# A change to a kernel

A Trainium2 kernel in raw Bass. Each change is traced through the code before it is run; then its result is given, and at the end why.

## The inputs

From the reference program:

~~~python
D_MODEL = 1024
BATCH = 1
SEQ = 1024
DEPTH = 1
CHUNK = 64
NORM_EPS = 1e-6
HG_HEADS = 4
HG_DK = 128
HG_DV = 128
HG_KEY = HG_HEADS * HG_DK
HG_VAL = HG_HEADS * HG_DV
GLA_HEADS = 4
GLA_DK = 64
GLA_DV = 128
GLA_KEY = GLA_HEADS * GLA_DK
GLA_VAL = GLA_HEADS * GLA_DV
GLA_RANK = 16
GLA_TAU = 16.0
ML_HEADS = 4
ML_DK = 64
ML_DV = 128
ML_KEY = ML_HEADS * ML_DK
ML_VAL = ML_HEADS * ML_DV
CONV_K = 4
D_MIX = HG_VAL + GLA_VAL + ML_VAL
SEGMENTS = (
    ("hg_q", HG_KEY), ("hg_f", HG_KEY), ("hg_i", HG_VAL), ("hg_z", HG_VAL),
    ("gla_q", GLA_KEY), ("gla_k", GLA_KEY), ("gla_v", GLA_VAL), ("gla_a", GLA_RANK), ("gla_z", GLA_VAL),
    ("ml_q", ML_KEY), ("ml_k", ML_KEY), ("ml_v", ML_VAL), ("ml_i", ML_HEADS), ("ml_f", ML_HEADS),
    ("ml_o", ML_VAL), ("ml_z", ML_VAL),
)
N_IN = (3 * HG_KEY + HG_VAL) - HG_KEY + HG_VAL + (2 * GLA_KEY + 2 * GLA_VAL + GLA_RANK) + (2 * ML_KEY + 3 * ML_VAL + 2 * ML_HEADS)
_first_inputs = first_inputs
RET_HEADS = 4
def setup_inputs(seed=0):
    out = dict(first_inputs(seed))
    for name, value in second_inputs(seed + 1).items():
        if name != "x":
            out[name + "_2"] = value
    for name, value in third_inputs(seed + 2).items():
        if name != "x":
            out[name + "_3"] = value
    return out
def setup_inputs(seed=0):
    import zlib
    import numpy as np
    out = dict(_drawn_inputs(seed))
    spreads = {}
    factors = {}
    for name, (base, spread) in spreads.items():
        noise = np.random.default_rng([zlib.crc32(name.encode()), seed]).standard_normal(out[name].shape)
        drawn = base * np.exp(spread * noise) if base else spread * noise
        out[name] = jnp.asarray(drawn.astype(out[name].dtype))
    for name, factor in factors.items():
        out[name] = (out[name] * factor).astype(out[name].dtype)
    return out
~~~

## The kernel

This version passes the check below. Parts that the changes do not touch are left out, as marked.

~~~python
import itertools
from contextlib import ExitStack
import numpy as np
import concourse.bass as bass
from concourse import mybir
from concourse.alu_op_type import AluOpType as ALU
ACT = mybir.ActivationFunctionType
F32 = mybir.dt.float32
F32R = mybir.dt.float32r
U32 = mybir.dt.uint32
P = 128
T = 1024
D = 1024
KD = D // P
C = 128
NCH = T // C
# ... lines 17 to 20 left out
    at, out = 0, {}
# ... lines 22 to 34 left out
    def __init__(self, eng, sem, base=0):
        self.eng, self.sem, self.base, self.k = eng, sem, base, 0
# ... lines 37 to 70 left out
    def sb(self, name, shape, dt=F32):
        return aligned_tensor(self.nc, self.ctx, f"{self.name}_{name}", shape, dt, self.side)
    def sem(self, name):
        self.sems.append(self.nc.alloc_semaphore(f"{self.name}_{name}"))
        return self.sems[-1]
# ... lines 76 to 85 left out
def pair(core, n):
    return core.ps[:, n * T:(n + 1) * T]
class TokenScales:
    def __init__(self, core, st, g1, g2, x, parked, park, room=None):
        self.core, self.g1, self.g2, self.x, self.parked, self.park = core, g1, g2, x, parked, park
# ... lines 91 to 104 left out
        core = self.core
# ... lines 106 to 143 left out
        var, step = self.var, Chain(dve, self.var_step)
# ... lines 145 to 153 left out
    def __init__(self, core, st, g1, g2, x, parked, park, room=None):
        self.core, self.g1, self.g2, self.x, self.parked, self.park = core, g1, g2, x, parked, park
# ... lines 156 to 160 left out
        self.scale = pair(core, 3)
# ... lines 162 to 164 left out
        core = self.core
# ... lines 166 to 178 left out
        for half in range(2):
# ... lines 180 to 191 left out
        for half in range(2):
# ... lines 193 to 207 left out
        for half in range(2):
# ... lines 209 to 213 left out
def norm_behind_border(core, name, x, halves, stream, out, parked=None, loads=()):
# ... lines 215 to 219 left out
        scale = pair(core, 3)
# ... lines 221 to 279 left out
def norm_and_first_tile(core, name, x, halves, stream, out, parked=None, loads=(), park=None):
# ... lines 281 to 285 left out
        scale = pair(core, 1)
# ... lines 287 to 338 left out
        self.core, self.x, self.gain, self.diag, self.scale = core, x, gain, diag, pair(core, 2)
# ... lines 340 to 344 left out
        for half in range(2):
# ... lines 346 to 419 left out
    def load(self, sp, k, u=0, per=0):
# ... lines 421 to 423 left out
        at = (u * per + k) * P if fixed else sp.snap(u * (per * P) + k * P)
# ... lines 425 to 427 left out
        s, at = k % self.RING, self.slot(k)
# ... lines 429 to 440 left out
        at = self.slot(k)
# ... lines 442 to 457 left out
        for half, k in sorted(order, key=lambda at: at[1]) if arriving else order:
# ... lines 459 to 481 left out
        for n, (half, ky, t, w, y, start, stop) in enumerate(
                self.passes(self.slot(k), halves, nk, part, y_cut is not None)):
# ... lines 484 to 492 left out
        for n, (part, (half, ky, t, w, y, start, stop)) in enumerate(todo):
# ... lines 494 to 506 left out
        for n, (half, ky, t, w, y, start, stop) in enumerate(self.passes(self.slot(k), halves, arriving=True)):
# ... lines 508 to 514 left out
        for at, _, t, w, y, start, stop in self.passes(self.slot(k), halves):
# ... lines 516 to 520 left out
        for n, (half, ky, t, w, y, start, stop) in enumerate(
                self.passes(self.slot(k), halves or (self.y_hi, self.y_lo), arriving=arriving)):
# ... lines 523 to 543 left out
    def __init__(self, core, st, stream, pair_n, base, before, kinds, places, ring=2):
        self.core, self.stream, self.out, self.slots = core, stream, pair(core, pair_n), 2 * ring
        self.n, self.first, self.per = len(kinds), base + before, before + len(kinds)
        self.kinds, self.places = kinds, places
        self.sb = st.sb("fill_out", [P, 2 * ring, 512])
# ... lines 549 to 564 left out
        i, half, s = n // 2, n % 2, n % self.slots
# ... lines 566 to 573 left out
        at = act.snap(u * (stride * P) + first * P)
# ... lines 575 to 592 left out
        rows = [sg[:, 0, :], sg[:, 1, :], first_other[:, 0, :], first_other[:, 1, :]]
# ... lines 594 to 607 left out
        scale = pair(core, 3)
# ... lines 609 to 862 left out
        self.shifted, self.exped, self.step = st.sem("lb_shifted"), st.sem("lb_exped"), st.sem("lb_step")
# ... lines 864 to 870 left out
    def finish(self, dve):
        step = Chain(dve, self.step)
        dve.wait_ge(self.exped, 1)
        step(dve.reciprocal(self.one[:, :], self.e[:, :]))
        step(dve.tensor_tensor(self.e[:, :], self.e[:, :], self.one[:, :], ALU.mult))
        step(dve.tensor_tensor(self.lb, self.e[:, :], self.e[:, :], ALU.subtract))
        step(dve.tensor_scalar(self.om, self.lb, -1.0, 1.0, ALU.mult, ALU.add))
class Gates:
    H = 4
    def __init__(self, core, st, stream, w_a2, gl, rows_dram, room, scratch):
        self.core, self.stream, self.w_a2, self.gl, self.rows_dram = core, stream, w_a2, gl, rows_dram
        H = self.H
        self.b, self.ip, self.ke, self.m = (room[0:H, n, :] for n in range(4))
        held, ks, self.wa2 = scratch
        self.lf, self.mag, self.lam, self.aT = held[0:H, 0, :], held[0:H, 1, :], held[0:H, 1, :], ks[64:80, 1, :]
# ... lines 886 to 903 left out
        core, step = self.core, Chain(act, self.act_step)
# ... lines 905 to 907 left out
        step(act.activation(self.mag, self.mag, ACT.Exp, scale=-1.0))
        act.activation(self.mag, self.mag, ACT.Ln, bias=1.0).then_inc(self.softened, 1)
# ... lines 910 to 914 left out
    def finish(self, act, exped, stored):
        act.activation(self.eb, self.b, ACT.Exp)
        act.activation(self.m, self.m, ACT.Exp, scale=-1.0)
        act.activation(self.ke, self.ke, ACT.Exp).then_inc(exped, 1)
        act.wait_ge(exped, 1)
        for n, r in enumerate((self.b, self.ip, self.ke, self.m, self.eb)):
            act.dma_start(self.rows_dram[n * self.H:(n + 1) * self.H, :], r).then_inc(stored, 16)
    def read_out(self, dve, freed):
        core, gl, H = self.core, self.gl, self.H
        step = Chain(dve, self.dve_step)
# ... lines 925 to 941 left out
        gl, H = self.gl, self.H
        step = Chain(dve, self.dve_step, 2)
# ... lines 944 to 960 left out
def hg_branch(core, stream, d, gl, half_mask, fill_kinds, fill_places, parts, ahead, y, room):
    ahead, next_in, next_loaded = ahead
    units, order = 4, ["f", "q", "v", "z"]
# ... lines 964 to 969 left out
    with Stage(core.nc, "hg") as st:
# ... lines 971 to 975 left out
        att, state = st.sb("att", [P, T]), st.sb("state", [P, NCH, P])
# ... lines 977 to 982 left out
        A, B = [pair(core, 0), pair(core, 1)], pair(core, 2)
# ... lines 984 to 1202 left out
def gla_branch(core, stream, base, source, gl, half_mask, fill_kinds, fill_places, parts, ahead, y, gates):
    units, nsub, NE = 2, 2, LEVELS + 1
# ... lines 1205 to 1208 left out
    with Stage(core.nc, "gla") as st:
# ... lines 1210 to 1212 left out
        q, k, att, b = inputs_now[:, 0, :], inputs_now[:, 1, :], inputs_now[:, 2:4, :], st.sb("b", [P, T])
        v = st.sb("v", [P, NCH, nsub, P])
        ex, qs, ks = st.sb("ex", [P, 2, T]), st.sb("qs", [P, 2, T]), st.sb("ks", [P, 2, T])
        state = st.sb("state", [P, NCH, P])
# ... lines 1217 to 1221 left out
        A, B = [pair(core, 0), pair(core, 1)], pair(core, 2)
# ... lines 1223 to 1247 left out
        def _(pe):
            for u in range(units):
# ... lines 1250 to 1301 left out
                for c in range(1, NCH):
                    cs = slice(c * C, c * C + C)
                    for sub in range(nsub):
                        ins = pe.matmul(A[sub][:, cs], state[rows(sub), c, :], q[rows(sub), cs], start=False, stop=True,
                                        skip_group_check=True)
# ... lines 1307 to 1362 left out
        def _(dve):
# ... lines 1364 to 1387 left out
            with dve.Fori(0, units) as u:
# ... lines 1389 to 1393 left out
                decay = flat(gl[:, bass.ds(u, 1), :])
# ... lines 1395 to 1437 left out
def mlstm_branch(core, stream, base, source, rows_dram, x_park, y, x, y_ml):
    units, nsub, H = 2, 2, 4
# ... lines 1440 to 1443 left out
    with Stage(core.nc, "ml") as st:
# ... lines 1445 to 1447 left out
        cols = st.sb("cols", [P, NCH * 4 * H])
# ... lines 1449 to 1452 left out
        brep, qdec, att = st.sb("brep", [P, nsub, T]), st.sb("qdec", [P, T]), st.sb("att", [P, nsub, T])
        state, diag = st.sb("state", [P, NCH, P]), st.sb("diag", [P, NCH, C])
# ... lines 1455 to 1463 left out
        A, B, F = [pair(core, 0), pair(core, 1)], pair(core, 2), pair(core, 3)
# ... lines 1465 to 1517 left out
        def _(pe):
# ... lines 1519 to 1529 left out
            for u in range(units):
# ... lines 1531 to 1564 left out
                for sub in range(nsub):
                    for c in range(NCH):
                        cs, n = slice(c * C, c * C + C), sub * 512 + c
                        pe.matmul(A[sub][:, cs], v[:, c, sub, :], att[:, sub, cs], start=first_in_bank(c), stop=True,
                                  skip_group_check=True)
                        pe.matmul(B[:, n:n + 1], att[:, sub, cs], core.ones[:, 0:1], start=(c == 0), stop=True,
                                  skip_group_check=True)
                for c in range(1, NCH):
                    cs = slice(c * C, c * C + C)
                    for sub in range(nsub):
                        pe.matmul(A[sub][:, cs], state[rows(sub), c, :], q[rows(sub), cs], start=False, stop=True,
                                  skip_group_check=True)
                    for sub in range(nsub):
                        r, n = rows(sub), sub * 512 + c
                        ins = pe.matmul(B[:, n:n + 1], q[r, cs], nstate[r, c:c + 1], start=False, stop=True,
                                        skip_group_check=True)
# ... lines 1581 to 1639 left out
        def _(dve):
# ... lines 1641 to 1646 left out
            for u in range(units):
# ... lines 1648 to 1675 left out
                    dve.scalar_tensor_tensor(a, chunks(A[sub]), 64 ** -0.5, a, ALU.mult, ALU.mult).then_inc(S["att_ready"], 1)
# ... lines 1677 to 1700 left out
                raw = B.rearrange("p (h x) -> p h x", h=nsub)[:, :, 0:NCH]
# ... lines 1702 to 1786 left out
def block_1(core, d):
    AHEAD = 8
    with Stage(core.nc, "b1") as st:
# ... lines 1790 to 1792 left out
        with Stage(core.nc, "vd") as s2:
# ... lines 1794 to 1796 left out
            kinds = [(ACT.Identity, ("gla_qk", 0, 1)), (ACT.Identity, ("gla_v", 0, 1)), (ACT.Silu, ("gla_z", 0, 1)),
# ... lines 1798 to 1802 left out
            kinds = [(f, (c, n, 2)) for c, f in (("ml_v", ACT.Identity), ("ml_o", ACT.Sigmoid), ("ml_z", ACT.Silu))
# ... lines 1804 to 1843 left out
    for h, half, quarter in itertools.product(range(RH), range(2), range(4)):
        rows = i["w_in_2"][0].reshape(4, 2, P, -1)[quarter]
        at = SEG2["v"][0] + h * RDV
# ... lines 1847 to 1860 left out
def retention_branch(core, stream, d):
    order = ["q0", "q1", "k0", "k1"] + ["v0", "v1", "v2", "v3"] * 2 + ["g0", "g1", "g2", "g3"]
    nt, kept, units, NV = len(order), len(order) - 4, RH, RDV // P
    with Stage(core.nc, "ret") as st:
# ... lines 1865 to 1869 left out
        att, v_mean = st.sb("att", [P, T]), st.sb("v_mean", [P, NCH])
# ... lines 1871 to 1878 left out
        A, B = pair(core, 0), [pair(core, 2), pair(core, 3)]
# ... lines 1880 to 2063 left out
def convolution_and_projections(core, stream, first_tile, uT, conv_park, o_dram, gates, mixed, x_park, gain, border, following):
# ... lines 2065 to 2069 left out
    with Stage(core.nc, "conv") as st:
# ... lines 2071 to 2331 left out
        def _(dve):
# ... lines 2333 to 2412 left out
            for k in range(KD):
                if k == 0:
                    add(KD + 5)
                dve.wait_ge(activated, k + 1)
# ... lines 2417 to 2462 left out
SBW, SSH, RWW = 512, 16, 512
# ... lines 2464 to 2473 left out
    rw, sb = [tile("lo", 0)], []
# ... lines 2475 to 2477 left out
        sb += [tile(n, 2 * u + s) for s in range(2) for n in ("xs", "z")] + [tile("g_ssd", 2 * u + s) for s in range(2)]
# ... lines 2479 to 2481 left out
def columns_3(i):
    cw, cb, mu = i["conv_w_3"][0], i["conv_b_3"][0], i["rw_mu_3"][0]
# ... lines 2484 to 2494 left out
    rw, sb, ssd = (in_tiles(i["w_in_3"][0], t) for t in tile_order_3())
# ... lines 2496 to 2506 left out
def stick_breaking_branch(core, stream, base, y, shared, sb_park, xz_park, gate_park, y_park):
    units, nt, NB = 4, 4, NCH
# ... lines 2509 to 2511 left out
    with Stage(core.nc, "sb") as st:
# ... lines 2513 to 2516 left out
        soft, keep, later, att = (core.xT[:, n:n + 2, :] for n in (0, 2, 4, 6))
# ... lines 2518 to 2568 left out
        def _(pe):
            def out(u, m):
                lo = first_key(m)
                pe.wait_ge(S["diag_ready"], u * NS + (2 * m + 2))
                for sub in range(2):
                    ins = pe.matmul(O[rows(sub), lo:lo + C], v[:, NB - 1 - m, rows(sub)], diag[:, sub, :],
                                    start=(lo + C) % 512 == 0, stop=True, skip_group_check=True)
                    if m == 0:
                        ins.then_inc(S["out_done"], 1)
                pieces = spans(lo + C)
                for n, (a, b) in enumerate(pieces):
                    for sub in range(2):
                        ins = pe.matmul(O[rows(sub), a:b], v[:, NB - 1 - m, rows(sub)], att[:, sub, a:b],
                                        start=False, stop=True, skip_group_check=True)
                        if n == len(pieces) - 1:
                            ins.then_inc(S["out_done"], 1)
            def add_to(sub, mat, src, pieces):
                for a, b in pieces:
                    ins = pe.matmul(Z[sub][:, a:b], minus[:, mat, :], src[:, sub, a:b], start=False, stop=True,
                                    skip_group_check=True)
# ... lines 2589 to 2641 left out
        def _(act):
# ... lines 2643 to 2647 left out
            with act.Fori(0, units) as u:
                step = Chain(act, S["act_step"], u * (NS + NB))
                kept = 0
                for m in range(NB):
# ... lines 2652 to 2670 left out
                    for sub in range(2):
                        act.wait_ge(S["sum_done"], u * NS + (2 * m + sub + 1))
                        if m:
                            act.wait_ge(S["out_done"], u * NS + (2 * m + sub - 1))
                        act.activation(att[:, sub, lo:T], Z[sub][:, lo:T], ACT.Exp).then_inc(S["att_expd"], 1)
# ... lines 2676 to 2687 left out
        def _(dve):
            dve.memset(diag[:, :, :], 0.0).then_inc(S["unit_free"], 1)
            with dve.Fori(0, units) as u:
# ... lines 2691 to 2733 left out
                dve.wait_ge(S["out_done"], u * NS + NS)
                dve.wait_ge(y_loaded, 16 * units)
                yo = flat(y[:, bass.ds(u, 1), :])
# ... lines 2737 to 2748 stand in the diff
             "exped", "turned", "prod_done", "b_turned", "b_kept", "dve_step", "act_step", "stored"))
        a_head = core.col("a_head", 0)[0:H, :]
        x_pre, ct_raw, raw = flat(room[:, 0:2, :])[:, 0:3 + T], room[:, 2, :], room[:, 4:8, :]
# ... lines 2752 to 2755 left out
        def _(sp):
# ... lines 2757 to 2759 left out
            for k in range(4):
                sp.dma_start(raw[:, k, :], y_park[k * P:(k + 1) * P, :]).then_inc(raw_loaded, 16)
            sp.wait_ge(exped, 1)
            sp.dma_start(rows_dram[0:H, :], cs[:, :]).then_inc(stored, 16)
            sp.dma_start(rows_dram[H:2 * H, :], ec[:, :]).then_inc(stored, 16)
            sp.wait_ge(stored, 32)
            crep, erep, c_loaded, e_loaded = decay_rows
            for sub in range(2):
                sp.dma_start(crep[:, sub, :], rows_dram[sub:sub + 1, :].to_broadcast([P, T])).then_inc(c_loaded, 16)
            for sub in range(2):
                sp.dma_start(erep[groups[sub], :], rows_dram[H + sub:H + sub + 1, :].to_broadcast([64, T])).then_inc(e_loaded, 16)
# ... lines 2771 to 2773 left out
                stream.cut_tile(pool, base + stream.RING - 1 + n)
        @block.tensor
        def _(pe):
# ... lines 2777 to 2786 stand in the diff
                s = slice(c * C, c * C + C)
                ins = pe.transpose(pair(core, 0)[:, s], bt[:, s], core.ident[:, :])
            ins.then_inc(b_turned, 1)
            pe.wait_ge(activated, 2)
# ... lines 2791 to 2796 left out
        def _(act):
            step = Chain(act, act_step)
            act.activation(a_head, core.col("a_log", 0)[0:H, :], ACT.Exp).then_inc(a_ready, 1)
            act.wait_ge(mag_ready, 1)
            step(act.activation(mag[:, :], mag[:, :], ACT.Exp, scale=-1.0))
            act.activation(mag[:, :], mag[:, :], ACT.Ln, bias=1.0).then_inc(softened, 1)
            act.wait_ge(stream.done, 4 * (base + 2))
# ... lines 2804 to 2810 stand in the diff
            act.activation(pre[:, 1, 3:3 + T], pair(core, 2), ACT.Copy).then_inc(evacuated, 1)
            act.wait_ge(x_done, 1)
            act.activation(xs[:, 0, :], xs[:, 0, :], ACT.Silu, bias=core.col("ssd_cb", 0))
            act.wait_ge(b_turned, 1)
            act.activation(btok[:, :, :], chunks(pair(core, 0)), ACT.Copy).then_inc(b_kept, 1)
            act.wait_ge(conv_done, 2)
            bias = core.col("ssd_cb", KD + 1)
            for g, r in enumerate(groups):
                ins = act.activation(ct[r, g, :], ct_raw[r, :], ACT.Silu, bias=bias[r, :])
            ins.then_inc(activated, 1)
            for g, r in enumerate(groups):
                act.activation(ct[groups[1 - g], g, :], ct_raw[r, :], ACT.Silu, bias=bias[r, :])
            act.wait_ge(raw_loaded, 64)
            for k in range(4):
                act.activation(o_hi[:, k, :], raw[:, k, :], ACT.Copy)
# ... lines 2826 to 2831 stand in the diff
            step(dve.tensor_scalar(dt_raw[:, :], pair(core, 0)[0:H, :], core.col("dt_bias", 0)[0:H, :], None, ALU.add))
            dve.scalar_tensor_tensor(mag[:, :], dt_raw[:, :], -1.0, dt_raw[:, :], ALU.mult, ALU.max).then_inc(mag_ready, 1)
            dve.wait_ge(softened, 1)
            step(dve.scalar_tensor_tensor(dt[:, :], dt_raw[:, :], 0.0, mag[:, :], ALU.max, ALU.add))
            dve.wait_ge(a_ready, 1)
            step(dve.tensor_scalar(dt_raw[:, :], dt[:, :], a_head, -1.0, ALU.mult, ALU.mult))
            for c in range(NCH):
                s = slice(c * C, c * C + C)
                ins = dve.tensor_tensor_scan(cs[:, s], dt_raw[:, s], dt_raw[:, s], 0.0, ALU.add, ALU.bypass)
            step(ins)
            last = chunks(cs[:, :])[:, :, C - 1:C].to_broadcast([H, NCH, C])
            dve.tensor_tensor(chunks(de[:, :]), last, chunks(cs[:, :]), ALU.subtract).then_inc(cs_ready, 1)
            step(dve.memset(pre[:, :, 0:3], 0.0))
            for n, dst in enumerate((bt, ct_raw)):
                dve.wait_ge(evacuated, n + 1)
                step(dve.tensor_scalar(dst[:, :], pre[:, n, 0:T], core.col("ssd_cw0", KD + n), None, ALU.mult))
                for j in range(1, 4):
                    ins = dve.scalar_tensor_tensor(dst[:, :], pre[:, n, j:j + T], core.col(f"ssd_cw{j}", KD + n),
# ... lines 2850 to 2852 left out
                ins.then_inc(conv_done, 1)
                if n == 0:
                    dve.wait_ge(x_loaded, 16)
                    x, taps = xs[:, 0, :], Chain(dve, x_step)
                    taps(dve.tensor_scalar(x, x_pre[:, 0:T], core.col("ssd_cw0", 0), None, ALU.mult))
                    for j in range(1, 4):
                        ins = dve.scalar_tensor_tensor(x, x_pre[:, j:j + T], core.col(f"ssd_cw{j}", 0), x, ALU.mult, ALU.add)
                        if j < 3:
# ... lines 2861 to 2869 stand in the diff
                                  per_chunk(core.tri[:, :]), ALU.mult)
def ssd_branch(core, stream, base, xz_park, rows_dram, cols, ct, btok, cb, decay_rows, xs, y_hi, y, sums, y_park, gate_park, out_park):
    units, H = 8, SSH
    colv = cols[:, :].rearrange("p (n c h) -> p n c h", n=3, c=NCH)
    with Stage(core.nc, "ssd") as st:
        pre = st.sb("pre", [P, 2, 3 + T])
        xdt, xend = st.sb("xdt", [P, NCH, P]), st.sb("xend", [P, NCH, P])
# ... lines 2877 to 2887 stand in the diff
        y_loaded = st.sem("sb_loaded")
        y_rounded, y_cut, kept, gated = (st.sem(n) for n in ("y_rounded", "y_cut", "kept", "gated"))
        g_loaded, stored = ([st.sem(f"{n}{s}") for s in range(4)] for n in ("g_loaded", "stored"))
        acc, sq = raw[1][:, 0, :], raw[1][:, 1:3, :]
# ... lines 2892 to 2894 left out
        A, F, X, U = (pair(core, n) for n in range(4))
# ... lines 2896 to 2902 left out
        def _(sp):
            def load_pre(u):
                if u >= 3:
                    sp.wait_ge(conv_done, u - 2)
                sp.dma_start(pre[:, u % 2, 3:], xz_park[2 * u * P:(2 * u + 1) * P, :]).then_inc(loaded[u % 2], 16)
            def load_z(u):
                if u >= 4:
# ... lines 2910 to 2916 stand in the diff
            def load_e(u):
                sp.wait_ge(state_ready, u)
                sp.wait_ge(cdec_ready, u)
                for sub, h in enumerate(heads):
                    r = H + u * 2 + sub
                    sp.dma_start(erep[h, :], rows_dram[r:r + 1, :].to_broadcast([64, T])).then_inc(e_loaded, 16)
# ... lines 2923 to 2938 left out
            for k in range(4):
                sp.dma_start(raw[1][:, k, :], y_park[(4 + k) * P:(5 + k) * P, :]).then_inc(y_loaded, 16)
# ... lines 2941 to 2955 left out
                if u + 1 < units:
                    load_gates(u + 1, 1)
# ... lines 2958 to 2967 stand in the diff
                pool.wait_ge(e_loaded, u * 32 + 32)
# ... lines 2969 to 2976 stand in the diff
                if u:
                    pe.wait_ge(activated, u)
                for c in range(NCH):
                    s = slice(c * C, c * C + C)
                    ins = pe.transpose(X[:, s], xs[:, u % 2, s], core.ident[:, :])
                ins.then_inc(x_turned, 1)
# ... lines 2983 to 2985 left out
            def update(u):
                pe.wait_ge(x_ready, u + 1)
                g = u // 4
                for c in range(NCH - 1):
                    for h in heads:
                        ins = pe.matmul(U[h, c * 64:c * 64 + 64], btok[:, c, g * 64:g * 64 + 64], xend[:, c, h],
                                        start=True, stop=True)
                ins.then_inc(update_done, 1)
            def products(u):
                pe.wait_ge(state_ready, u + 1)
                pe.wait_ge(cdec_ready, u + 1)
                pe.wait_ge(att_ready, u * 2 + 2)
                pe.wait_ge(out_free, u + 1)
                for c in range(NCH):
                    s = slice(c * C, c * C + C)
                    for sub, h in enumerate(heads):
                        pe.matmul(A[h, s], xdt[:, c, h], att[:, u % 2, sub, s], start=first_in_bank(c), stop=True,
# ... lines 3003 to 3009 stand in the diff
                first = 0 if u % 4 == 0 else 16
                fill(u, 0, first)
# ... lines 3012 to 3017 left out
        def _(act):
            def silu(u):
# ... lines 3020 to 3039 stand in the diff
                    act.activation(y_hi[:, k, :], raw[1][:, k, :], ACT.Copy).then_inc(y_rounded, 1)
            def keep(u, n):
                half = n % 2
                act.wait_ge(gated, 4 * u + n + 1)
                act.wait_ge(stream.done, 4 * (base + u) + n + 1)
# ... lines 3045 to 3072 stand in the diff
                act.wait_ge(z_loaded[u], 16)
                act.activation(y[:, u, :], y[:, u, :], ACT.Silu).then_inc(z_ready, 1)
# ... lines 3075 to 3079 left out
        @block.vector
        def _(dve):
            step = Chain(dve, dve_step)
# ... lines 3083 to 3090 stand in the diff
                    if j < 3:
                        taps(ins)
# ... lines 3093 to 3101 stand in the diff
                return colv[:, n, :, u * 2:u * 2 + 2].unsqueeze(3).to_broadcast([P, NCH, 2, 64])
            def take_x(u):
                dve.wait_ge(x_turned, u + 1)
# ... lines 3105 to 3118 stand in the diff
                ins.then_inc(state_ready, 1)
            def gate(u, n):
                s, half = slot(u, n // 2), n % 2
# ... lines 3122 to 3125 left out
            def cut_branch(b):
                for k in range(4):
                    if b:
                        dve.wait_ge(y_rounded, k + 1)
                    dve.tensor_tensor(y_lo[:, k, :], raw[b][:, k, :], y_hi[:, k, :], ALU.subtract).then_inc(y_cut, 1)
# ... lines 3131 to 3137 left out
            dve.memset(pre[:, :, 0:3], 0.0).then_inc(pre_set, 1)
            dve.sem_inc(out_free, 1)
            dve.wait_ge(pre_set, 1)
            for u in range(units):
                if u:
                    dve.wait_ge(out_done, u)
# ... lines 3144 to 3158 left out
                if u + 1 < units:
                    mask(u + 1)
                gate(u, 2)
# ... lines 3162 to 3169 stand in the diff
    nt, units = 4, 4
    r, k, v, kk, b, lw, cum, bonus = (F[:, n, :] for n in range(8))
    NL = LEVELS - 1
    with Stage(core.nc, "rw") as st:
        up, yo = st.sb("up", [P, P]), st.sb("yo", [P, T])[:, :]
        raw = st.sb("raw", [P, 1 + T])
        next_in, next_loaded = shared
        tok = next_in[:, :, :].rearrange("p n (c d) -> p n c d", c=NCH)
        at = st.sb("at", [P, T])
        ar, ab = (st.sb(n, [P, 2, NCH, C]) for n in ("ar", "ab"))
        ak = ar
        X, (XT, al1) = raw[:, 1:], (st.sb(n, [P, T]) for n in ("XT", "al1"))
# ... lines 3182 to 3188 left out
        S = {n: st.sem(n) for n in (
            "up_loaded", "y_stored", "evacuated", "unit_free", "raw_free", "mixed", "silu_done", "low_done", "low_kept",
            "kk_raw", "kk_hi", "squared", "normed", "floored", "log_norm", "rooted", "bonus_raw", "bonus_hi", "bonus_in", "bonus_done", "cum_ready", "expd", "factors", "turned", "tok_ready",
# ... lines 3192 to 3227 left out
        def _(sp):
# ... lines 3229 to 3242 left out
            sp.wait_ge(S["out_done"], units)
            for s in fill.stored:
                sp.wait_ge(s, 16 + 32 * fill.n // fill.slots)
            for n, sem in enumerate(next_loaded):
# ... lines 3247 to 3251 left out
        def _(pe):
# ... lines 3253 to 3292 left out
            with pe.Fori(0, units) as u:
# ... lines 3294 to 3331 left out
                for l in range(1, NL):
# ... lines 3333 to 3335 left out
                    else:
                        wait_alone(pe, S["x_ready"], u * (NL - 1) + (l - 1), S["passed"])
# ... lines 3338 to 3348 left out
                pe.wait_ge(S["x_ready"], u * (NL - 1) + (NL - 1))
# ... lines 3350 to 3405 left out
                for c in range(NCH):
# ... lines 3407 to 3409 left out
                    for sub in range(2):
                        pe.matmul(PA[rows(sub), cs(c)], sa[:, c, sub, :], by_chunk_of(ab, sub, c), start=False, stop=True,
                                  skip_group_check=True)
                for sub, c in OTHER_BANKS:
                    ins = pe.matmul(PA[rows(sub), cs(c)], M[rows(sub), c, :], r[rows(sub), cs(c)], start=False, stop=True,
                                    skip_group_check=True)
                ins.then_inc(S["out_done"], 1)
# ... lines 3417 to 3425 left out
        def _(act):
# ... lines 3427 to 3432 left out
            act.activation(raw[:, 1:], PC, ACT.Copy).then_inc(S["lo_raw"], 1)
            act.wait_ge(S["lo_mixed"], 1)
            act.activation(lo[0:64, :], lo[0:64, :], ACT.Tanh).then_inc(S["lo_ready"], 1)
            with act.Fori(0, units) as u:
                for t in range(nt):
                    act.wait_ge(stream.done, u * (4 * per_unit) + 4 * (RW_UNIT + t + 1))
                    act.wait_ge(S["raw_free"], u * nt + (t + 1))
                    act.activation(raw[:, 1:], (PA, PB)[t % 2], ACT.Copy).then_inc(S["evacuated"], 1)
# ... lines 3441 to 3451 left out
                act.activation(tmp[:, :], tmp[:, :], ACT.Exp, scale=-0.5).then_inc(S["rooted"], 1)
# ... lines 3453 to 3459 left out
                act.activation(tmp[:, :], cum, ACT.Exp, scale=-1.0).then_inc(S["expd"], 1)
                act.wait_ge(S["expd"], u * 2 + 1)
                act.activation(cum, cum, ACT.Exp).then_inc(S["expd"], 1)
# ... lines 3463 to 3481 left out
                act.wait_ge(S["out_done"], u + 1)
# ... lines 3483 to 3587 left out
                    dve.tensor_tensor(xe, xe, level_views(PB, l)[0], ALU.add).then_inc(S["x_ready"], 1)
# ... lines 3589 to 3635 left out
def block_3(core, d):
    nc = core.nc
    with Stage(nc, "b3") as st:
        with Stage(nc, "h3", side="right") as st_h:
# ... lines 3640 to 3661 left out
            cols = core.cols[:, 0:3 * NCH * SSH]
            ct, btok, cb = s2.sb("ct", [P, 2, T]), s2.sb("btok", [P, NCH, P]), s2.sb("cb", [P, 2, T])
            decay_rows = (s2.sb("crep", [P, 2, T]), s2.sb("erep", [P, T]), s2.sem("c_loaded"), s2.sem("e_loaded"))
            s3 = at_ssd.enter_context(Stage(nc, "ssdo"))
            xs, o_hi = s3.sb("xs", [P, 2, T]), s3.sb("o_hi", [P, 4, T], F32R)
# ... lines 3667 to 3696 left out
        for a, b, at in ([(*segs, 0)] if isinstance(segs, tuple) else segs):
# ... lines 3698 to 3710 left out
    for n, at in (("ml_i", 0), ("ml_f", 32), ("gla_a", 64)):
# ... lines 3712 to 3719 left out
def pack_columns(i):
    index, parts, at = {}, [], 0
    for name, vec in columns(i):
        n = -(-vec.size // P)
        col = np.zeros(n * P, np.float32)
# ... lines 3725 to 3766 left out
def build(nc, d, out, index, blocks=(1, 2, 3)):
    core = Core()
    core.nc, core.index, core.out = nc, index, out
    Stage.ended, Stage.cleared = [], []
    with ExitStack() as ctx:
        core.ps = ctx.enter_context(nc.psum_tensor("ps", [P, 8 * 512], F32))
        if LEFT_START % ALIGN:
            ctx.enter_context(nc.sbuf_tensor("left_start", [P, -LEFT_START % ALIGN // 4], F32))
        core.xT = ctx.enter_context(nc.sbuf_tensor("xT", [P, KD, T], F32))
        core.cols = aligned_tensor(nc, ctx, "cols_sb", list(d["cols"].shape))
        core.col = lambda name, n: core.cols[:, index[name] + n:index[name] + n + 1]
        core.col_at = lambda name, n: core.cols[:, bass.ds(n + index[name], 1)]
        core.const = lambda v: core.col(v, 0)
        core.scales = aligned_tensor(nc, ctx, "token_scales", [P, 2, NCH])
# ... lines 3781 to 3814 left out
~~~

## The check

Each version is built for the chip and then run in the instruction-level simulator with its race detector on. The run must end, and the outputs must be finite and agree with the reference within bounds. A version can fail by a data race, a semaphore race, a deadlock, NaN or inf, wrong values, a read of memory that it has not written, or a refusal by the build. The simulator fills memory that was never written with NaN and refuses most reads of bytes that still belong to an earlier tile. The race detector takes semaphore waits and drains, with what follows from them, as order. Queue order serves between TensorE's matmuls and transposes, except in the row-tile case below; on another engine it does not order a compute instruction's write after an earlier compute instruction's read, whatever the distance. It also counts as data races, when nothing orders them, two engines on one PSUM bank and 32-partition quadrant, reads included; two matmuls from different row tiles of one tiling mode into one bank and quadrant; and two Pool instructions in which different Q7 cores both read or both write the same 16 partitions, the cores being counted from each operand's start partition. A wait on an engine's compute instruction covers its earlier compute instructions. Most reads of SBUF or PSUM bytes last written under another tensor's name are refused, padding included.

## Change 1, to the kernel above

~~~diff
--- before.py
+++ after.py
@@ -2737,12 +2737,12 @@
                 dve.tensor_tensor(yo, yo, O, ALU.mult).then_inc(S["unit_free"], 1)
                 step.ends(NS + NB)
 def ssd_gates(core, stream, base, rows_dram, cols, ct, btok, cb, decay_rows, room, xz_park, y_park, xs, o_hi):
-    H = SSH
+    H, WIDE = SSH, 64 + SSH
     with Stage(core.nc, "ssdgate") as st:
         pre, bt = st.sb("pre", [P, 2, 3 + T]), room[:, 3, :]
         groups = [slice(g * 64, g * 64 + 64) for g in range(2)]
-        dt_raw, mag, dt, cs = (st.sb(n, [H, T]) for n in ("raw", "mag", "dt", "cs"))
-        ec, de = dt_raw, mag
+        dt_raw, mag, dt, rows = (st.sb(n, [parts, T]) for n, parts in (("raw", H), ("mag", H), ("dt", H), ("rows", 64 + H)))
+        ec, de, cs, dt_row, de_row = dt_raw, mag, rows[0:H, :], rows[32:32 + H, :], rows[64:64 + H, :]
         (evacuated, conv_done, activated, mag_ready, softened, a_ready, cs_ready, exped, turned,
          prod_done, b_turned, b_kept, dve_step, act_step, stored) = (st.sem(n) for n in (
              "evacuated", "conv_done", "activated", "mag_ready", "softened", "a_ready", "cs_ready",
@@ -2777,10 +2777,10 @@
             for n in range(1, 3):
                 stream.multiply(pe, pair(core, n), base + n)
             pe.wait_ge(exped, 1)
-            for n, r in enumerate((cs, dt, de)):
-                for c in range(NCH):
-                    ins = pe.matmul(pair(core, 3)[:, (n * NCH + c) * H:(n * NCH + c + 1) * H],
-                                    r[:, c * C:c * C + C], core.ident[0:H, 0:H], start=True, stop=True)
+            for c in range(NCH):
+                at = c // 4 * 512 + c % 4 * WIDE
+                ins = pe.matmul(pair(core, 3)[:, at:at + WIDE], rows[:, c * C:c * C + C], core.ident[0:WIDE, 0:WIDE],
+                                start=True, stop=True)
             ins.then_inc(turned, 1)
             pe.wait_ge(activated, 1)
             for c in range(NCH):
@@ -2804,7 +2804,8 @@
             act.activation(pre[:, 0, 3:3 + T], pair(core, 1), ACT.Copy).then_inc(evacuated, 1)
             act.wait_ge(cs_ready, 1)
             act.activation(ec[:, :], cs[:, :], ACT.Exp)
-            act.activation(de[:, :], de[:, :], ACT.Exp).then_inc(exped, 1)
+            act.activation(dt_row, dt[:, :], ACT.Copy)
+            act.activation(de_row, de[:, :], ACT.Exp).then_inc(exped, 1)
             act.wait_ge(conv_done, 1)
             act.activation(bt[:, :], bt[:, :], ACT.Silu, bias=core.col("ssd_cb", KD)).then_inc(activated, 1)
             act.wait_ge(stream.done, 4 * (base + 3))
@@ -2826,6 +2827,7 @@
         @block.vector
         def _(dve):
             step = Chain(dve, dve_step)
+            dve.memset(rows[:, :], 0.0)
             dve.memset(x_pre[:, 0:3], 0.0).then_inc(x_padded, 1)
             dve.wait_ge(x_padded, 1)
             dve.wait_ge(stream.done, 4 * (base + 1))
@@ -2861,9 +2863,11 @@
                             taps(ins)
                     ins.then_inc(x_done, 1)
             dve.wait_ge(turned, 1)
-            step(dve.tensor_copy(cols[:, :], pair(core, 3)[:, 0:3 * NCH * H]))
-            dt_cols, de_cols = (cols[:, n * NCH * H:(n + 1) * NCH * H] for n in (1, 2))
-            dve.tensor_tensor(de_cols, de_cols, dt_cols, ALU.mult)
+            kinds = cols[:, :].rearrange("p (n b c h) -> p n b c h", n=3, b=2, h=H)
+            turned_rows = pair(core, 3).rearrange("p (b x) -> p b x", b=2)[:, :, 0:4 * WIDE].rearrange("p b (c x) -> p b c x", c=4)
+            step(dve.tensor_copy(kinds[:, 1, :, :, :], turned_rows[:, :, :, 32:32 + H]))
+            dve.tensor_scalar(kinds[:, 0, :, :, :], turned_rows[:, :, :, 0:H], -1.0, None, ALU.mult)
+            dve.tensor_tensor(kinds[:, 2, :, :, :], turned_rows[:, :, :, 64:64 + H], kinds[:, 1, :, :, :], ALU.mult)
             for g in range(2):
                 dve.wait_ge(prod_done, g + 1)
                 dve.tensor_tensor(chunks(cb[:, g, :]), chunks(pair(core, 1 + g)),
@@ -2877,11 +2881,12 @@
         crep, erep, c_loaded, e_loaded = decay_rows
         cdec = st.sb("cdec", [P, T])
         att = st.sb("att", [P, 2, 2, T])
-        state = st.sb("state", [P, NCH, 64])
-        (pre_set, out_free, conv_done, activated, clamped, expd, att_ready, x_turned, x_ready, update_done, state_ready, out_done,
-         z_ready, unit_done, conv_step, dve_step) = (st.sem(n) for n in (
-             "pre_set", "out_free", "conv_done", "activated", "clamped", "expd", "att_ready", "x_turned", "x_ready", "update_done",
-             "state_ready", "out_done", "z_ready", "unit_done", "conv_step", "dve_step"))
+        state, skips = st.sb("state", [P, NCH - 1, 64]), st.sb("skips", [P, P])
+        skips_ready = st.sem("skips_ready")
+        (pre_set, out_free, conv_done, activated, decayed, att_ready, x_turned, x_ready, update_done, state_ready, out_done,
+         z_ready, conv_step, dve_step) = (st.sem(n) for n in (
+             "pre_set", "out_free", "conv_done", "activated", "decayed", "att_ready", "x_turned", "x_ready", "update_done",
+             "state_ready", "out_done", "z_ready", "conv_step", "dve_step"))
         y_lo = st.sb("o_lo", [P, 4, T], F32R)
         raw = (y[:, 4:8, :], sums)
         sg, ev = st.sb("sg", [P, 4, T]), st.sb("ev", [P, 2, 512])
@@ -2910,7 +2915,7 @@
                     sp.wait_ge(y_cut, 4)
                 sp.dma_start(y[:, u, :], xz_park[(2 * u + 1) * P:(2 * u + 2) * P, :]).then_inc(z_loaded[u], 16)
             def load_c(u):
-                sp.wait_ge(clamped, 2 * u)
+                sp.wait_ge(decayed, 2 * u)
                 for sub in range(2):
                     r = u * 2 + sub
                     sp.dma_start(crep[:, sub, :], rows_dram[r:r + 1, :].to_broadcast([P, T])).then_inc(c_loaded, 16)
@@ -2958,10 +2963,6 @@
             store_part(units - 1, 1)
             for s in range(4):
                 sp.wait_ge(stored[s], 16 * (units // 2))
-        def finish(eng, u):
-            eng.wait_ge(z_ready, u + 1)
-            eng.wait_ge(out_free, u + 2)
-            eng.tensor_tensor(y[:, u, :], y[:, u, :], xs[:, u % 2, :], ALU.mult).then_inc(unit_done, 1)
         @block.gpsimd
         def _(pool):
             for u in range(units):
@@ -2969,8 +2970,6 @@
                 if u:
                     pool.wait_ge(out_done, u)
                 pool.tensor_tensor(cdec[:, :], ct[:, u // 4, :], erep[:, :], ALU.mult).then_inc(cdec_ready, 1)
-                if u:
-                    finish(pool, u - 1)
         @block.tensor
         def _(pe):
             def turn(u):
@@ -3003,7 +3002,11 @@
                                   skip_group_check=True)
                 for sub, c in OTHER_BANKS:
                     s, h = slice(c * C, c * C + C), heads[sub]
-                    ins = pe.matmul(A[h, s], state[h, c, :], cdec[h, s], start=False, stop=True, skip_group_check=True)
+                    pe.matmul(A[h, s], state[h, c - 1, :], cdec[h, s], start=False, stop=True, skip_group_check=True)
+                pe.wait_ge(skips_ready, u + 1)
+                for half in range(2):
+                    t = slice(half * 512, half * 512 + 512)
+                    ins = pe.matmul(A[:, t], skips[:, :], xs[:, u % 2, t], start=False, stop=True, skip_group_check=True)
                 ins.then_inc(out_done, 1)
             turn(0)
             for u in range(units):
@@ -3020,20 +3023,15 @@
                 act.wait_ge(conv_done, u)
                 x = xs[:, u % 2, :]
                 act.activation(x, x, ACT.Silu, bias=core.col("ssd_cb", u)).then_inc(activated, 1)
-            def clamp(u, sub):
+            def decay(u, sub):
                 act.wait_ge(c_loaded, 32 * u + 32)
                 if u >= 2:
                     act.wait_ge(out_done, u - 1)
                 for c in range(NCH):
                     s = slice(c * C, c * C + C)
-                    ins = act.activation(att[:, u % 2, sub, s], crep[:, sub, s], ACT.Relu, scale=-1.0,
+                    ins = act.activation(att[:, u % 2, sub, s], crep[:, sub, s], ACT.Exp,
                                          bias=colv[:, 0, c, u * 2 + sub:u * 2 + sub + 1])
-                ins.then_inc(clamped, 1)
-            def decays(u):
-                act.wait_ge(clamped, 2 * u + 2)
-                for sub in range(2):
-                    a = att[:, u % 2, sub, :]
-                    act.activation(a, a, ACT.Exp, scale=-1.0).then_inc(expd, 1)
+                ins.then_inc(decayed, 1)
             def round_y():
                 act.wait_ge(y_loaded, 64)
                 for k in range(4):
@@ -3045,28 +3043,25 @@
                 act.activation(ev[:, half, :], F[:, half * 512:half * 512 + 512], ACT.Copy).then_inc(kept, 1)
             def square(e):
                 act.wait_ge(y_cut, 8)
-                act.wait_ge(unit_done, e + 1)
+                act.wait_ge(out_free, e + 2)
                 if e >= 3:
                     act.wait_ge(summed, e - 2)
                 act.activation(sq[:, e % 2, :] if e else acc, y[:, e, :], ACT.Square).then_inc(squared, 1)
             act.sem_inc(kept, 2)
             act.sem_inc(gated, 2)
             for sub in range(2):
-                clamp(0, sub)
-            decays(0)
+                decay(0, sub)
             for u in range(units):
                 if u == 0:
                     keep(u, 0)
                 if u + 1 < units:
-                    clamp(u + 1, 0)
+                    decay(u + 1, 0)
                 stream.round_tile(act, base + stream.RING - 1 + u)
                 if u:
                     keep(u, 0)
                 if u + 1 < units:
-                    clamp(u + 1, 1)
+                    decay(u + 1, 1)
                 keep(u, 1)
-                if u + 1 < units:
-                    decays(u + 1)
                 keep(u, 2)
                 if u + 1 < units:
                     silu(u + 1)
@@ -3083,8 +3078,6 @@
             def convolve(u):
                 x, taps = xs[:, u % 2, :], Chain(dve, conv_step, 3 * (u - 1))
                 dve.wait_ge(loaded[u % 2], 16 * ((u - 1) // 2) + 16)
-                if u >= 2:
-                    dve.wait_ge(unit_done, u - 1)
                 taps(dve.tensor_scalar(x, pre[:, u % 2, 0:T], core.col("ssd_cw0", u), None, ALU.mult))
                 for j in range(1, 4):
                     ins = dve.scalar_tensor_tensor(x, pre[:, u % 2, j:j + T], core.col(f"ssd_cw{j}", u), x, ALU.mult, ALU.add)
@@ -3093,9 +3086,9 @@
                 ins.then_inc(conv_done, 1)
             def mask(u):
                 for sub in range(2):
-                    dve.wait_ge(expd, u * 2 + (sub + 1))
+                    dve.wait_ge(decayed, u * 2 + (sub + 1))
                     a = att[:, u % 2, sub, :]
-                    dve.tensor_tensor(a, a, cb[:, u // 4, :], ALU.mult).then_inc(att_ready, 1)
+                    dve.scalar_tensor_tensor(a, a, 1.0, cb[:, u // 4, :], ALU.min, ALU.mult).then_inc(att_ready, 1)
             def by_head(ap):
                 return ap.rearrange("p c (s d) -> p c s d", s=2)
             def spread(u, n):
@@ -3105,14 +3098,15 @@
                 dve.tensor_tensor(by_head(xend[:, :, :]), by_head(chunks(X)), spread(u, 2), ALU.mult).then_inc(x_ready, 1)
                 dve.tensor_tensor(by_head(xdt[:, :, :]), by_head(chunks(X)), spread(u, 1), ALU.mult)
             def take_out(u):
-                x = xs[:, u % 2, :]
-                dve.scalar_tensor_tensor(x, x, core.col("d_skip", u), A, ALU.mult, ALU.add).then_inc(out_free, 1)
+                dve.wait_ge(z_ready, u + 1)
+                dve.tensor_tensor(y[:, u, :], y[:, u, :], A, ALU.mult).then_inc(out_free, 1)
             def advance_state(u):
                 dve.wait_ge(e_loaded, u * 32 + 32)
                 dve.wait_ge(update_done, u + 1)
-                step(dve.tensor_copy(state[:, 1, :], U[:, 0:64]))
+                dve.tensor_scalar(skips[:, :], core.ident[:, :], core.col("d_skip", u), None, ALU.mult).then_inc(skips_ready, 1)
+                step(dve.tensor_copy(state[:, 0, :], U[:, 0:64]))
                 for c in range(1, NCH - 1):
-                    ins = dve.scalar_tensor_tensor(state[:, c + 1, :], state[:, c, :], erep[:, c * C + C - 1:c * C + C],
+                    ins = dve.scalar_tensor_tensor(state[:, c, :], state[:, c - 1, :], erep[:, c * C + C - 1:c * C + C],
                                                    U[:, c * 64:c * 64 + 64], ALU.mult, ALU.add)
                     if c < NCH - 2:
                         step(ins)
@@ -3162,8 +3156,6 @@
                 gate(u, 3)
             dve.wait_ge(out_done, units)
             take_out(units - 1)
-            dve.wait_ge(unit_done, units - 1)
-            finish(dve, units - 1)
 OTHER_BANKS = [(1, 4), (0, 1), (1, 5), (0, 2), (1, 6), (0, 3), (1, 7), (1, 1), (0, 4), (1, 2), (0, 5), (1, 3), (0, 6), (0, 7)]
 def rwkv_branch(core, stream, w_up, lo, F, shared, y_park, gate_park, sb_park):
     order = ["r", "k", "v", "g"]
~~~

### Trace

1. The hunks, in the diff's order.
 - `ssd_gates` tensors: `cs` becomes `rows[0:16]` of a new [80, T] tensor. `dt_row` is `rows[32:48]` and `de_row` is `rows[64:80]`.
 - PE in the gates: 24 small matmuls into pair 3 become 8 wide ones, 80 columns each.
 - ACT in the gates: a copy of `dt` into `dt_row`, and the Exp of `de` now goes to `de_row`.
 - DVE in the gates: a memset of `rows`, and `cols` rebuilt from strided PSUM views with kind 0 negated.
 - `ssd_branch` tensors: `state` has 7 slots, `skips` [P, P] is new. Semaphores `clamped`, `expd` and `unit_done` go; `decayed` and `skips_ready` come.
 - SP waits on `decayed`; Pool loses `finish`.
 - PE: state index c-1, and two skip matmuls per unit.
 - ACT: Relu then Exp becomes one Exp; `square` waits on `out_free`.
 - DVE: `convolve` loses a wait; `mask` takes a min with 1.0; `take_out` multiplies `y` by `A`; `advance_state` writes `skips`; the tail loses `finish`.

2. Who writes all 80 partitions of `rows` before PE reads them? `dve.memset(rows[:, :], 0.0)` is followed by the `x_padded` increment and `dve.wait_ge(x_padded, 1)`, which covers the earlier memset. The scans into `cs` come later, so the overlapping writes are ordered. ACT writes `dt_row` and `de_row` after `cs_ready`, incremented by a DVE instruction behind that wait and behind the `step` that wrote `dt`. PE waits for `exped`, on the last ACT write. Partitions 16-31 and 48-63 hold zero. The starts 0, 32 and 64 are quadrant starts with 16 partitions each. SP stores `cs` after `exped` too.

3. Wide matmuls: K = 80, M = 128, N = 80, with `ident[0:80, 0:80]`. For c = 0, `at` = 0; c = 3 gives 240..320; c = 4 gives 512; c = 7 gives 752..832. Each stays inside bank 6 or 7. Every one has start=True; the PSUM page of the Trainium skill says that clears bits and not data, and nothing accumulates here, so earlier chunks survive.

4. Column layout: 384 = 3 * 2 * 4 * 16, so the implied c is 4. Element (n, b, c, h) sits at n*128 + (4b + c)*16 + h, which equals `colv`'s (n, chunk, h). The `turned_rows` view takes 0:320 of each 512, then 4 by 80. Slices 0:16, 32:48 and 64:80 are cs, dt and exp(de). Each access has three free dimensions. The last product reads one PSUM input and one SBUF input, `kinds[:, 1]`, which sits behind `step`. The number of steps stays one. Kind 0 is -cs and kind 2 is de*dt.

5. Decay arithmetic: the old value was exp(-relu(cs_s - cs_t)), that is exp(min(cs_t - cs_s, 0)). The new one is min(exp(cs_t - cs_s), 1), the same function. For t < s the exponent is positive and may be large, depending on inputs not shown. Could inf reach an output? `ALU.min` with 1.0 comes before the multiplication by `cb`, so inf becomes 1 and the masked product is 0; no inf times 0 arises. An infinite value inside `att` itself before the mask remains possible, a residual doubt that the printed lines do not measure.

6. `decayed` counts: each `decay(u, sub)` adds one, in order, so unit u reaches 2u + 2. `load_c(u)` waits for 2u, thus both readers of the former `crep`; u = 7 needs 14. `mask(u)` waits for 2u + sub + 1 before touching that half. Overwriting `att[:, u % 2]` at u = 2 waits for `out_done` 1, at u = 7 for 6, so the products of unit u-2 are finished.

7. State indices: slot 0 is U of chunk 0; for c = 1..6, slot c = slot c-1 times the end decay of chunk c, plus U. Old slot c+1 had that same value. PE reads slot c-1 for c = 1..7, that is slots 0..6, all written before `state_ready`.

8. Skip matmuls: `skips[k, m]` is ident times d_skip[k], so the product adds d_skip[m]*x[m, t]. Each covers 512 columns, one bank of pair 0. Are the bits set there? The `xdt` products, K = 128, wrote all eight chunks and both 64-partition halves first, so every column adds. The row tiles of the state matmuls are 64 rows and the skip ones use the full array, so these are not two row tiles of one tiling mode. PE writes PSUM in issue order. `out_done` now sits on the last skip matmul and covers all.

9. `skips` reuse: PE waits for u + 1 before reading. Does DVE overwrite it too early? Iteration u starts with `dve.wait_ge(out_done, u)`, which is completion of the products of u-1. `advance_state(u)` is later in the loop, although its call is left out; it also waits `update_done` u + 1, which follows `x_ready` u + 1. Each increment in `step` semantics is unchanged.

10. `xs` reuse: PE now reads `xs[:, u % 2]` late, and `convolve(u)` lost its wait. It needs `out_done` at least u-1. Its call is left out. The old wait for `unit_done` u-1 needed the `out_free` increment of `take_out(u-2)`, issued by the same DVE stream; the old kernel could finish only if `take_out(u-2)` came first in that stream. That call follows `wait_ge(out_done, u - 1)`. So u = 2 is behind `out_done` 1 and u = 7 behind 6. The SiLU of the current unit was finished before `turn(u)` passed `activated`.

11. `take_out(u)` waits `z_ready` u + 1, so `y[:, u, :]` is loaded and gated by ACT. `A` is PSUM and `y` SBUF, legal for DVE. `out_free` is 1 at the start and u + 2 after `take_out(u)`; `products(u)` asks for u + 1 and `square(e)` for e + 2, both matching. After the tail call, `take_out(7)`, the count is 9.

12. Can the earlier `z_ready` wait form a cycle? In iteration u DVE waits for ACT's end of u-1. ACT needs `gated` 4(u-1) + 3, incremented by `gate(u-1, 2)` in the prior DVE iteration, `conv_done` u, and a stream pass. Formerly `convolve(u + 1)` already waited for the same `z_ready` through Pool. The stream pass belongs to PE's unit u-1 by its count; some PE lines are left out, but no printed line makes it need DVE after `take_out(u-1)`. At u = 4 `load_z` waits `y_cut` 4, from branch 0, printed as needing no later output.

13. Space: `rows` takes the same bytes per partition as old `cs`. `state` falls by 256 bytes and `skips` adds 512, a net 256 bytes; the total cannot be formed.

14. No fault was found. The riskiest access is the unguarded `convolve` write against PE's late read of `xs`, closed by DVE's `out_done` wait. The possible inf before the min and the hidden stream lines leave some doubt. The forecast is a pass.

Verdict before the run: it passes the check (chance of passing: 83 in 100).

### Result

The version produced NaN or inf.

~~~text
NonfiniteError: dt.float32@ssds_crep_set+1024:[[2048, 128], [1, 128]]_acted has 341 nonfinite elements, 2.081298828125%
~~~

## Trying a fix

Step 5 found this fault and dismissed it. The named `crep` view, offset 1024, is `sub` 1, chunk 0, and its `ACT.Exp` output has 341 of 128 * 128 elements nonfinite, the overflow at t < s. The min in `mask` comes too late. A repair must clamp the exponent before Exp, which needs positive `cs` columns for the Relu.

~~~diff
--- before.py
+++ after.py
@@ -2867,5 +2867,5 @@
             turned_rows = pair(core, 3).rearrange("p (b x) -> p b x", b=2)[:, :, 0:4 * WIDE].rearrange("p b (c x) -> p b c x", c=4)
             step(dve.tensor_copy(kinds[:, 1, :, :, :], turned_rows[:, :, :, 32:32 + H]))
-            dve.tensor_scalar(kinds[:, 0, :, :, :], turned_rows[:, :, :, 0:H], -1.0, None, ALU.mult)
+            dve.tensor_copy(kinds[:, 0, :, :, :], turned_rows[:, :, :, 0:H])
             dve.tensor_tensor(kinds[:, 2, :, :, :], turned_rows[:, :, :, 64:64 + H], kinds[:, 1, :, :, :], ALU.mult)
             for g in range(2):
@@ -2883,5 +2883,5 @@
         att = st.sb("att", [P, 2, 2, T])
         state, skips = st.sb("state", [P, NCH - 1, 64]), st.sb("skips", [P, P])
-        skips_ready = st.sem("skips_ready")
+        skips_ready, clamped = st.sem("skips_ready"), st.sem("clamped")
         (pre_set, out_free, conv_done, activated, decayed, att_ready, x_turned, x_ready, update_done, state_ready, out_done,
          z_ready, conv_step, dve_step) = (st.sem(n) for n in (
@@ -3030,7 +3030,10 @@
                 for c in range(NCH):
                     s = slice(c * C, c * C + C)
-                    ins = act.activation(att[:, u % 2, sub, s], crep[:, sub, s], ACT.Exp,
+                    ins = act.activation(att[:, u % 2, sub, s], crep[:, sub, s], ACT.Relu, scale=-1.0,
                                          bias=colv[:, 0, c, u * 2 + sub:u * 2 + sub + 1])
-                ins.then_inc(decayed, 1)
+                ins.then_inc(clamped, 1)
+                act.wait_ge(clamped, u * 2 + sub + 1)
+                a = att[:, u % 2, sub, :]
+                act.activation(a, a, ACT.Exp, scale=-1.0).then_inc(decayed, 1)
             def round_y():
                 act.wait_ge(y_loaded, 64)
~~~

Relu(cs_s - cs_t) is never negative, so Exp with scale -1.0 stays within 0 and about 1. `clamped` reaches 2u + sub + 1 just before each Exp, and `decayed` keeps its counts for `load_c` and `mask`. No tensor is added, and one semaphore returns where the change removed three. The remaining risk is a second fault in the skip matmuls or the later `xs` reads, which the early stop could have hidden; the printed waits cover both. Chance of passing: 88 in 100.

The patched version passed the check.

The run confirms that a clamp before Exp cures the fault at its source; the patched version was not run on a chip. It gives up the single activation pass and the negated kind 0, and leaves the min in `mask` redundant. The forecast's "the printed waits cover both" goes too far: the calls of `convolve` and `advance_state` are left out, so for `xs` and for the rewriting of `skips` that order was inferred. The rest of the change stayed and passed, though no run tested a hunk alone.

## Why change 1 failed

The rule comes from the message and the check's own terms: an infinity in an activation's result fails, even if a later instruction would remove it. Before the change, `ACT.Relu` with a positive kind 0 bounded every exponent at 0 before `ACT.Exp` ran.

On a chip, not run, the code's min with 1.0 would turn an infinite or large finite value into 1 before `cb` multiplies it, so likely only the checker objects.

The trace in hindsight. Step 5 went wrong. It found the positive exponent for t < s, then rested on "inf becomes 1 and the masked product is 0" and asked whether inf could reach an output. The check also fails an intermediate inf, so the min in `mask`, on another engine and later, could not close the question. Step 14 kept this as leftover doubt and named the `xs` overwrite as the riskiest access instead.

With 128 tokens to a chunk, an average drop of about 0.7 per token in `cs` passes 88.7, near which float32 exp overflows, over the whole chunk. The values of `a_log` and `dt_bias` are not printed, so the size could be judged likely rather than proved, but no step did this sum.

Step 12 names the wrong increment. `act.sem_inc(gated, 2)` starts the count two ahead, so if each gate adds one, which the left-out lines of `gate` do not show, 4(u-1) + 3 is reached by `gate(u-1, 0)` and not by `gate(u-1, 2)`. The earlier gate does not harm that step's conclusion.

The counts in steps 4, 6, 7, 11 and 13 hold on recount. The patched version keeps the wide transpose, `skips` and the removed `unit_done` waits, so those did not fail the check.

To carry over. When a clamp moves from before an exponential to after it, bound the exponent over the masked positions too, using the chunk length, because this check refuses an infinite intermediate that a later min would have removed.
